# A change to a kernel

A Trainium2 kernel in raw Bass. Each change is traced through the code before it is run; then its result is given, and at the end why.

## The inputs

From the reference program:

~~~python
D_MODEL = 1024
BATCH = 1
SEQ = 256
DEPTH = 2
CHUNK = 64
HEAD_DIM = 64
N_SELF_HEADS = 12
N_DIFF_HEADS = 6
N_MEM_HEADS = 4
N_MEM = 256
SELF_WIDTH = N_SELF_HEADS * HEAD_DIM
MEM_WIDTH = N_MEM_HEADS * HEAD_DIM
IN_WIDTH = 3 * SELF_WIDTH + MEM_WIDTH
LEFT_CHUNKS = 8
BAND = (LEFT_CHUNKS + 1) * CHUNK
REL_CLIP = 128
N_REL = 2 * REL_CLIP + 1
Q_BLOCK = 128
D_FF = 2816
ROPE_THETA = 10000.0
EPS = 1e-6
NEG_INF = -1e30
N_MIXERS = 2
N_A_LAYERS = (DEPTH + 1) // 2
N_B_LAYERS = DEPTH // 2
DEPTH_2 = 1
N_MIXERS_2 = 3
N_LAYERS_A = len(range(0, DEPTH_2, N_MIXERS_2))
N_LAYERS_B = len(range(1, DEPTH_2, N_MIXERS_2))
N_LAYERS_C = len(range(2, DEPTH_2, N_MIXERS_2))
DEEPNORM_ALPHA = (2.0 * DEPTH_2) ** 0.25
DEEPNORM_BETA = (8.0 * DEPTH_2) ** -0.25
LN_EPS = 1e-5
A_HEADS = 8
A_HEAD_DIM = D_MODEL // A_HEADS
MOBA_BLOCK = 256
MOBA_TOPK = 3
MOBA_Q_CHUNK = 16
REL_BUCKETS = 32
REL_MAX_DIST = 128
B_GROUPS = 8
B_WIDTH = 2 * D_MODEL
B_CHUNK = 128
C_HEADS = 4
C_CHUNK = 64
def setup_inputs(seed=0):
    out = dict(first_inputs(seed))
    for name, value in second_inputs(seed + 1).items():
        if name != "x":
            out[name + "_2"] = value
    return out
def setup_inputs(seed=0):
    import zlib
    import numpy as np
    out = dict(_drawn_inputs(seed))
    spreads = {}
    factors = {'mem_norm': 6.696,
     'mem_q_norm': 8.0,
     'mem_k_norm': 8.0,
     'a_q_norm': 4.641,
     'a_k_norm': 6.18,
     'b_q_norm': 2.953,
     'b_k_norm': 2.827,
     'b_lambda_k1': 2.8,
     'b_lambda_k2': 2.752,
     'b_subln': 3.146,
     'moe_b_router_2': 2.833,
     'moe_b_gate_up_2': 8.0,
     'moe_b_down_2': 8.0}
    for name, (base, spread) in spreads.items():
        noise = np.random.default_rng([zlib.crc32(name.encode()), seed]).standard_normal(out[name].shape)
        drawn = base * np.exp(spread * noise) if base else spread * noise
        out[name] = __import__('jax').numpy.asarray(drawn.astype(out[name].dtype))
    for name, factor in factors.items():
        out[name] = (out[name] * factor).astype(out[name].dtype)
    return out
~~~

## The kernel

This version passes the check below. Parts that the changes do not touch are left out, as marked.

~~~python
from contextlib import ExitStack
import math
import numpy as np
import concourse.bass as bass
from concourse import mybir
F32 = mybir.dt.float32
F32R = mybir.dt.float32r
BF16 = mybir.dt.bfloat16
I32 = mybir.dt.int32
ALU = mybir.AluOpType
ACT = mybir.ActivationFunctionType
AX = mybir.AxisListType
P = 128
D = 1024
KT = D // P
TB = 2
S = TB * P
HD = 64
D_FF = 2816
SELF_W = 768
IN_W = 2560
IN_ORDER = (4, 0, 1, 2, 3)
# ... lines 23 to 44 left out
FFN_PAIRS = D_FF // 256
FFN_C = 3 * FFN_PAIRS
KV_C, IN_C, OUT_C = 2, 10, 4
LAYER_C = 2 * FFN_C + KV_C + IN_C + OUT_C
MOBA_IN_C = 12
# ... lines 50 to 59 left out
REL_W = 256
# ... lines 61 to 64 left out
def build(nc, a, out):
    with ExitStack() as ctx:
        sem = lambda name: ctx.enter_context(nc.semaphore(name))
        def sb(name, shape, dt=F32, stack=ctx):
            return stack.enter_context(nc.sbuf_tensor("sb_" + name, shape, dt))
# ... lines 70 to 77 left out
        nat, more_raw = nat_more[:, 0, :].rearrange("p (b d) -> p b d", b=TB), nat_more[:, 1, :]
# ... lines 79 to 94 left out
        chunk_mask = sb("chunk_mask", [P, REL_W], BF16)
        flip_bf = sb("flip_bf", [P, P], BF16)
# ... lines 97 to 105 stand in the diff
        y_lo = sb("y_lo", [P, 512], F32R, late)
        pick = sb("pick", [P, 2, TB, 4 * SLOTS], F32R, late)
        late.close()
        turned_rows = ExitStack()
        xT_hi = sb("xT_hi", [P, KT, S], F32R, turned_rows)
        xT_lo = sb("xT_lo", [P, KT, S], F32R, turned_rows)
# ... lines 112 to 122 left out
        prob = sb("prob", [P, 2, 4, S], stack=att)
        probT = sb("probT", [P, 4, TB, P], stack=att)
        sums = sb("sums", [P, TB, 32], stack=att)
        soft = sb("soft", [P, 2, 24], stack=att)
# ... lines 127 to 166 left out
        moe.close()
        turned_rows.close()
        halves = (slice(0, SLOTS), slice(SLOTS, P))
        ps = ctx.enter_context(nc.psum_tensor("ps", [P, 8, 512], F32))
# ... lines 171 to 176 stand in the diff
        hi_made, lo_made, chunk_used = sem("hi_made"), sem("lo_made"), sem("chunk_used")
        first_hi, first_lo = sem("first_hi"), sem("first_lo")
# ... lines 179 to 187 left out
        turned, turn_hi, turn_lo = sem("turned"), sem("turn_hi"), sem("turn_lo")
# ... lines 189 to 192 left out
        rel_loaded, ext_turned, ext_rows, ext_made, ext_copied, ext_stored, strip_loaded, strip_ready = (
            sem("rel_loaded"), sem("ext_turned"), sem("ext_rows"), sem("ext_made"), sem("ext_copied"),
            sem("ext_stored"), sem("strip_loaded"), sem("strip_ready"))
        mask_made = sem("mask_made")
        head_step, head_ms, head_std, heads_ready = (sem("head_step"), sem("head_ms"), sem("head_std"),
# ... lines 198 to 205 stand in the diff
        lam_step, lam_exp, trig_step, trig_sin, trig_gains = (sem("lam_step"), sem("lam_exp"), sem("trig_step"),
                                                              sem("trig_sin"), sem("trig_gains"))
# ... lines 208 to 234 left out
        c_out = lambda i: c_in(i) + IN_C
        c_ffn2 = lambda i: c_out(i) + OUT_C
        c_moba = 2 * LAYER_C
        c_moba_out = c_moba + MOBA_IN_C
# ... lines 239 to 241 left out
        loaded_no = lambda t, laps: 16 * (t // RING + 1) + 16 * laps
        g_kv, g_in, g_out = (lambda i: 8 * i), (lambda i: 8 * i + 1), (lambda i: 8 * i + 6)
# ... lines 244 to 251 stand in the diff
            groups = []
            if kind != "moba":
                groups = [dict(b=b, nk=TB, qk=[(12 + h // 2, 14 + h // 2, h % 2) for h in range(4)], bias=None,
                               dv=HD, v=("kvm", 256), o=SELF_W, n=4, diff=False) for b in range(TB)]
# ... lines 256 to 263 left out
            else:
                for b, h0 in order:
                    qk = [(h // 2, 6 + h // 2, h % 2) for h in range(h0, h0 + 4)]
                    if kind == "rel":
                        groups.append(dict(b=b, nk=b + 1, qk=qk, bias=(h0, 4), dv=HD, v=("pr", 2 * SELF_W + h0 * HD),
                                           o=h0 * HD, n=4, diff=False))
                    else:
# ... lines 271 to 276 stand in the diff
            return 3 * D if kind == "moba" else IN_W
        def pr_view(kind):
            w = pr_width(kind)
            return pr[:, 0:TB * w].rearrange("p (b w) -> p b w", b=TB)
        def head_squares(i):
            return (probT[:].rearrange("p a b c -> p (a b c)"), more_raw[:, 0:1024])[i]
# ... lines 283 to 285 left out
        def _(sp):
# ... lines 287 to 319 left out
            def load_strips(n, dst, h0, heads):
                for h in range(heads):
                    src = bass.AP(ext, (n * 12 + h0 + h) * 512, [[1, P], [1, REL_W]])
                    sp.dma_start(dst[:, h, :], src).then_inc(strip_loaded, 16)
            tok = lambda t: t.rearrange("(b p) d -> p b d", p=P)
            rows = lambda v, n: bass.AP(v.tensor, v.offset, [[0, P], [1, n]])
# ... lines 326 to 332 left out
            def small_loads():
# ... lines 334 to 337 left out
                for n, name in enumerate(("b_lambda_q1", "b_lambda_k1", "b_lambda_q2", "b_lambda_k2", "b_q_norm",
                                          "b_k_norm")):
                    sp.dma_start(bc[:, HD * n:HD * (n + 1)], rows(a[name][0], HD)).then_inc(small_loaded, 16)
                sp.dma_start(bc[:, 384:512], rows(a["b_subln"][0], P)).then_inc(small_loaded, 16)
                sp.dma_start(inv_row[:], rows(a["c_inv_freq"], 32)).then_inc(small_loaded, 16)
                with nc.allow_non_contiguous_dma(reason="256 positions, one per partition"):
                    sp.dma_start(pos_i[:], a["positions"][0].rearrange("(b p) -> p b", p=P)).then_inc(small_loaded, 16)
            for i in range(2):
# ... lines 346 to 350 left out
                product_chunks(c_kv(i), a["w_mem_kv"][i], (0,))
                product_chunks(c_in(i), a["w_in"][i], IN_ORDER[:2])
# ... lines 353 to 363 stand in the diff
            sp.wait_ge(o_made, u_moba)
            sp.dma_start(qk_flat[0:32, 0:2 * S], a["c_t5"]).then_inc(rel_loaded, 16)
# ... lines 366 to 368 left out
            load_strips(1, strip, 0, 8)
            product_chunks(c_moba + 4, a["a_w_in_2"][0], range(2, 6))
            product_chunks(c_moba_out, a["a_w_out_2"][0], range(2))
            def expert_chunk(part, e, j, t, laps=0):
# ... lines 373 to 377 left out
                if t >= RING or not isinstance(laps, int):
                    sp.wait_ge(chunk_used, used_no(t, laps) - RING)
                dst = slots[t % RING].rearrange("p (a n) -> p a n", a=4 if part == "down" else 2)
                sp.dma_start(dst, src).then_inc(slot_loaded[t % RING], 16)
            def last_loads(laps=0):
# ... lines 383 to 388 left out
                sp.wait_ge(chunk_used, used_no(t + 7, laps) - RING)
# ... lines 390 to 403 left out
            sp.wait_ge(o_made, u_moba + 4)
            sp.dma_start(masks[:], a["c_masks"]).then_inc(moe_loaded, 16)
            sp.dma_start(ln0[:, 0, :], rows(a["ln_g_2"][0, 0], D)).then_inc(moe_loaded, 16)
            sp.dma_start(ln0[:, 1, :], rows(a["ln_b_2"][0, 0], D)).then_inc(moe_loaded, 16)
# ... lines 408 to 414 stand in the diff
            sp.wait_ge(chunk_used, MOE_C0 - 1)
            expert_chunk("down", 0, 0, 5)
            sp.wait_ge(chunk_used, MOE_C0)
# ... lines 418 to 440 left out
            sp.wait_ge(chunk_used, ROUND_C * more + (MOE_C0 + ROUND_C - 2))
            for k, name in enumerate(("ln_g_2", "ln_b_2")):
                sp.dma_start(ln1[:, k, :], rows(a[name][0, 1], D)).then_inc(ln1_loaded, 16)
# ... lines 444 to 448 left out
        def _(pool):
# ... lines 450 to 452 left out
            for t in range(2):
# ... lines 454 to 459 left out
                for r in range(3):
                    if r:
                        pool.tensor_tensor(src, src, part, ALU.subtract).then_inc(bias_step, 1)
# ... lines 463 to 467 left out
                    last = pool.tensor_copy(bias_parts[32 * r:32 * r + 32, t * D:(t + 1) * D],
                                            part[32 * r:32 * r + 32, :])
                    if t < 1 or r < 2:
                        last.then_inc(bias_step, 1)
                        n += 1
                        pool.wait_ge(bias_step, n)
            last.then_inc(bias_made, 1)
            pool.wait_ge(flip_loaded, 16)
            pool.wait_ge(bias_made, 1)
            pool.tensor_copy(flip_bf[:], flip[:]).then_inc(mask_made, 1)
            pool.wait_ge(mask_made, 1)
            pool.memset(chunk_mask[:], 0.0).then_inc(mask_made, 1)
            pool.wait_ge(mask_made, 2)
            pool.memset(chunk_mask[64:P, 192:REL_W], NEG).then_inc(mask_made, 1)
            pool.wait_ge(strip_loaded, 16 * 8)
            pool.wait_ge(mask_made, 3)
            pool.memset(strip[64:P, :, 192:REL_W], NEG).then_inc(strip_ready, 1)
            pool.wait_ge(strip_loaded, 16 * 12)
            pool.memset(strip_b[64:P, :, 192:REL_W], NEG).then_inc(strip_ready, 1)
            pool.wait_ge(strip_ready, 2)
            pool.wait_ge(gcol_turned, 1)
            pool.tensor_scalar(grow[:], ident[:], ALPHA, None, ALU.mult).then_inc(scale_made, 1)
# ... lines 490 to 492 left out
        def _(sc):
            def cut(c, laps=0):
                sc.wait_ge(raw_loaded[c % RAW], 16 * (c // RAW + 1) + 16 * laps)
                if c >= CUT:
                    sc.wait_ge(chunk_used, c + 1 + LAP * laps - CUT)
                sc.activation(w_hi[:, c % CUT, :], raw[:, c % RAW, :], ACT.Copy).then_inc(hi_made, 1)
            def warm(func):
                sc.activation(stat[:, 12:13], stat[:, 14:15], func)
            def norm(n, t, src, ready=None):
                warm(ACT.Sqrt)
                if t:
                    sc.wait_ge(turned, 4 * t)
# ... lines 505 to 512 left out
            def turn(t, gain=None, base=0, part=range(4)):
                for q in part:
                    sc.wait_ge(turned, 4 * t + q + 1)
                    if gain is None:
                        sc.activation(xT_hi[:, 2 * q:2 * q + 2, :].rearrange("p a b -> p (a b)"), ps[:, q, :],
                                      ACT.Copy).then_inc(turn_hi, 1)
                    else:
                        for k in (2 * q, 2 * q + 1):
                            ins = sc.activation(xT_hi[:, k, :], ps[:, base + q, (k % 2) * S:(k % 2 + 1) * S],
                                                ACT.Identity, scale=gcol[:, gain + k:gain + k + 1])
                        ins.then_inc(turn_hi, 1)
# ... lines 524 to 547 left out
            def project(g0, c0, order, dst, during=None, heads_of=None, before_second=None, before_read=None):
                for n, col in enumerate(order):
                    g, c = g0 + n, c0 + 2 * n
                    late = heads_of is not None and n == 4
                    ahead = c + AHEAD < MOE_C0
                    if ahead and not late:
                        cut(c + AHEAD)
                    if n and heads_of is not None:
                        head_roots(heads_of, n)
                    if late:
                        cut(c + AHEAD)
                    if before_second:
                        before_second(n)
                    if ahead:
                        cut(c + 1 + AHEAD)
                    if during:
                        during()
                    if before_read:
                        before_read(n)
                    if dst is None:
                        continue
                    sc.wait_ge(chunk_used, c + 2)
                    bank = 4 + 2 * (g % 2)
                    ins = sc.activation(dst[:, :, 512 * col:512 * (col + 1)], ps[:, bank:bank + 2, :], ACT.Copy)
                    if heads_of is not None and 1 <= n <= 3:
                        sq = head_squares(heads_of).rearrange("p (b w) -> p b w", b=TB)
                        ins = sc.activation(sq, ps[:, bank:bank + 2, :], ACT.Square)
                    ins.then_inc(proj_read, 1)
# ... lines 576 to 589 left out
            def moba_keys():
                for t in range(8):
                    sc.wait_ge(qk_turned, 8 * 2 + 4 + t // 2 + 1)
                    sc.activation(qkT[:, 8 + t, :], ps[:, t // 2, (t % 2) * S:(t % 2 + 1) * S],
                                  ACT.Copy).then_inc(k_copied, 1)
            def sub_root(b):
# ... lines 596 to 601 stand in the diff
                    for h in range(4):
                        src = ps[:, 2 * p + h % 2, (h // 2) * S:(h // 2) * S + g["nk"] * P]
# ... lines 604 to 609 stand in the diff
                    if n_diff(groups, n) > 1:
                        sc.wait_ge(sub_squared, n_diff(groups, n) - 1)
                    h0, sq = g["o"] // P, ang[:].rearrange("p a b -> p (a b)")
                    for h in range(2):
                        ins = sc.activation(sq[:, h * P:(h + 1) * P], nat[:, g["b"], (h0 + h) * P:(h0 + h + 1) * P],
# ... lines 615 to 619 left out
                def remainder():
                    sc.wait_ge(ext_stored, 16)
                    if u0 == 0:
                        sc.wait_ge(heads_ready, 4)
                    for n in range(len(groups)):
                        g, u = groups[n], u0 + n
                        sc.wait_ge(probT_turned, u + 1)
                        if u:
                            sc.wait_ge(pv_done, u)
                        m = g["n"] * g["nk"] * P
                        sc.activation(probT[:].rearrange("p a b c -> p (a b c)")[:, 0:m],
                                      ps[:, 4:6, :].rearrange("p a b -> p (a b)")[:, 0:m],
# ... lines 632 to 643 stand in the diff
                        sub_root(0)
                return opening, remainder
# ... lines 646 to 656 left out
            def head_roots(i, n):
                s0 = head_sums(n)
                sc.wait_ge(head_ms, 4 * i + n)
                sc.activation(sums[:, :, s0:s0 + 8], sums[:, :, s0:s0 + 8], ACT.Sqrt).then_inc(head_std, 1)
# ... lines 661 to 673 left out
            for i in range(2):
                kind = ("rel", "diff")[i]
                rows = lambda n: [(x_updated, n + b) for b in range(TB)]
                norm(n_of(i, T_FFN1), t_of(i, T_FFN1), x, rows(3) if i else [(x_loaded, 16)] * TB)
                if i == 0:
# ... lines 679 to 681 left out
                    sc.activation(w_hi[:, 0, 0:CH // 2], raw[:, 0, 0:CH // 2], ACT.Copy).then_inc(first_hi, 1)
                    turn(0, gain0[T_FFN1], 0, range(1, 2))
                    sc.activation(w_hi[:, 0, CH // 2:CH], raw[:, 0, CH // 2:CH], ACT.Copy).then_inc(hi_made, 1)
# ... lines 685 to 693 left out
                sc.wait_ge(chunk_used, c_kv(i) + 2)
                sc.activation(kvm[:], ps[:, 0:2, :], ACT.Copy).then_inc(proj_read, 1)
                turn(t_of(i, T_MIX), gain0[T_MIX] + 8 * i, 2, range(2, 4))
                def later_tiles():
# ... lines 698 to 700 left out
                opening, remainder = attend(u_layer(i), attention_groups(kind), later_tiles, first_root if i == 1 else None)
                def between(n):
                    if n == 2:
                        tile_copies(i, kind, range(12, 16), 0)
                    elif n == 3:
                        opening()
                    elif n == 4:
# ... lines 708 to 714 stand in the diff
                ffn_phase(2 * i + 1, c_ffn2(i), (lambda_exps, nothing, nothing, sines) if i == 0 else ())
            turn(t_moba)
            opening, remainder = attend(u_moba, attention_groups("moba"))
# ... lines 718 to 724 stand in the diff
            first_layer_norm()
            turn(t_moe)
            for b in range(TB):
                sc.activation(xn_hi[:, b, :], x[:, b, :], ACT.Copy).then_inc(xn_hi_made, 1)
            sc.wait_ge(logits_done, 1)
            sc.activation(lgT[:], ps[0:2 * N_E, 0, 0:S], ACT.Copy).then_inc(logits_copied, 1)
            sc.wait_ge(shifted, TB)
            sc.activation(share[:], share[:], ACT.Exp).then_inc(route_exp, 1)
            def read_gate(t, laps):
                sc.wait_ge(chunk_used, used_no(t, laps))
                sc.activation(h_rows[:, 0, :], ps[:, 0, :], ACT.Copy).then_inc(gate_read, 1)
            def gate_rows(e, bank=3):
                sc.wait_ge(folded, 2 * e + 1)
                sc.activation(m_sig, ps[:, bank, :], ACT.Sigmoid, scale=SWIGLU_ALPHA).then_inc(m_sig_made, 1)
                sc.activation(m_g, ps[:, bank, :], ACT.Copy).then_inc(m_g_made, 1)
            def turned_picks(e, par):
                sc.wait_ge(pickT_turned, e + 1)
                sc.activation(pickT[:], ps[:, 3, 0:S], ACT.Copy)
                sc.activation(slot_gate[:, par:par + 1], ps[:, 3, S:S + 1], ACT.Copy).then_inc(pickT_made, 1)
            def outputs(e, par, t, laps):
                sc.wait_ge(pickT_made, e + 1)
                sc.wait_ge(chunk_used, used_no(t, laps))
# ... lines 747 to 786 left out
        def _(ve):
# ... lines 788 to 797 left out
            def turn(t, gain=None, base=0, part=range(4)):
                for q in part:
                    ve.wait_ge(turn_hi, 4 * t + q + 1)
                    hi = xT_hi[:, 2 * q:2 * q + 2, :].bitcast(F32)
                    if gain is None:
                        ve.tensor_tensor(xT_lo[:, 2 * q:2 * q + 2, :].rearrange("p a b -> p (a b)"), ps[:, q, :],
                                         hi.rearrange("p a b -> p (a b)"), ALU.subtract).then_inc(turn_lo, 1)
                    else:
                        for k in (2 * q, 2 * q + 1):
                            ins = ve.scalar_tensor_tensor(
                                out=xT_lo[:, k, :], in0=ps[:, base + q, (k % 2) * S:(k % 2 + 1) * S],
                                scalar=gcol[:, gain + k:gain + k + 1], in1=xT_hi[:, k, :].bitcast(F32),
                                op0=ALU.mult, op1=ALU.subtract)
                        ins.then_inc(turn_lo, 1)
# ... lines 812 to 843 left out
            def project(g0, c0, n_groups, add=None, heads_of=None, stats=None, before_heads=None, before_second=None,
                        after_cuts=None, outs_before=0):
                for n in range(n_groups):
                    g, c = g0 + n, c0 + 2 * n
                    late = heads_of is not None and n == 4
                    ahead = c + AHEAD < MOE_C0
                    if ahead and not late:
                        cut(c + AHEAD)
                    if before_heads:
                        before_heads(n)
                    if n and heads_of is not None:
                        head_norms(heads_of, n)
                    if late:
                        cut(c + AHEAD)
                    if before_second:
                        before_second(n)
                    if ahead:
                        cut(c + 1 + AHEAD)
                    if after_cuts:
                        after_cuts(n)
                    if add is None:
                        continue
                    bank = 4 + 2 * (g % 2)
                    if n == n_groups - 1:
                        for b in range(TB):
                            ve.wait_ge(*((out_half, outs_before + 1), (chunk_used, c + 2))[b])
                            cols = x[:, b, 512 * n:512 * (n + 1)]
                            ve.scalar_tensor_tensor(out=cols, in0=cols, scalar=add, in1=ps[:, bank + b, :], op0=ALU.mult,
                                                    op1=ALU.add).then_inc((out_added, proj_read)[b], 1)
                            if stats:
                                ve.wait_ge(*((out_added, outs_before + 1), (proj_read, g + 1))[b])
                                ve.bn_stats(row_stats[:, b, n, :], cols).then_inc(stats_made, 1)
                                stats(b)
                        continue
                    ve.wait_ge(chunk_used, c + 2)
                    cols = x[:, :, 512 * n:512 * (n + 1)]
                    ve.scalar_tensor_tensor(out=cols, in0=cols, scalar=add, in1=ps[:, bank:bank + 2, :],
                                            op0=ALU.mult, op1=ALU.add).then_inc(proj_read, 1)
                    if stats:
                        ve.wait_ge(proj_read, g + 1)
                        for b in range(TB):
                            ve.bn_stats(row_stats[:, b, n, :], x[:, b, 512 * n:512 * (n + 1)]).then_inc(stats_made, 1)
# ... lines 886 to 888 left out
            def head_norms(i, n):
# ... lines 890 to 895 left out
                col = IN_ORDER[n - 1]
                s0 = head_sums(n)
# ... lines 898 to 902 left out
                if n == 1:
                    if i == 0:
                        ve.wait_ge(ext_stored, 16)
                    for m, (src, c0, k, s1) in enumerate(spans):
                        rows = src[:, :, c0:c0 + k * HD]
# ... lines 908 to 917 left out
                for src, c0, k, s1 in spans:
                    rows = by_head(src[:, :, c0:c0 + k * HD], k)
                    over = sums[:, :, s1:s1 + k].unsqueeze(3).to_broadcast([P, TB, k, HD])
# ... lines 921 to 941 left out
            def moba_queries():
                for t in range(8):
                    ve.wait_ge(qk_turned, 8 * 2 + t // 2 + 1)
# ... lines 945 to 950 stand in the diff
                    s = ps[:, 2 * p:2 * p + 2, :].rearrange("p a (c k) -> p c a k", c=2)
                    for c in range(2):
                        ins = ve.tensor_reduce(soft[:, p, 2 * c:2 * c + 2], s[:, c, :, 0:g["nk"] * P], AX.X, ALU.max, negate=True)
                    ins.then_inc(max_made, 1)
                def follow(n):
                    g, u, p = groups[n], u0 + n, (u0 + n) % 2
                    ve.wait_ge(prob_made, u + 1)
                    if n >= 2:
# ... lines 959 to 964 stand in the diff
                            ve.tensor_scalar(soft[:, p, 12 + h:13 + h], soft[:, p, 9 + 2 * h:10 + 2 * h],
                                             lam[:, 5:6], None, ALU.mult).then_inc(mixed, 1)
                        ve.wait_ge(mixed, 6 * m - 4)
                        for h in range(2):
                            ve.tensor_scalar(prob[:, p, 2 * h + 1, keys], prob[:, p, 2 * h + 1, keys],
                                             soft[:, p, 12 + h:13 + h], None, ALU.mult).then_inc(mixed, 1)
                        ve.wait_ge(mixed, 6 * m - 2)
                        for h in range(2):
                            ve.scalar_tensor_tensor(out=prob[:, p, 2 * h, keys], in0=prob[:, p, 2 * h, keys],
                                                    scalar=soft[:, p, 8 + 2 * h:9 + 2 * h], in1=prob[:, p, 2 * h + 1, keys],
# ... lines 975 to 982 stand in the diff
                        ve.tensor_copy(dst, src).then_inc(o_made, 1)
                    else:
                        ve.tensor_tensor(heads(dst, k), heads(src, k),
                                         soft[:, p, 8:12].unsqueeze(2).to_broadcast([P, k, dv]), ALU.mult).then_inc(o_made, 1)
# ... lines 987 to 989 left out
                def remainder():
                    for n in range(len(groups) + 1):
                        if n < len(groups):
                            follow(n)
                        if n + 2 < len(groups):
                            lead(n + 2)
                        if n:
                            outputs(n - 1)
                            if groups[n - 1]["diff"] and n >= 7:
                                sub_norm(8 - n)
                return opening, remainder
            def sub_norm(b):
                ve.wait_ge(sub_squared, (6, 3)[b])
                ve.tensor_scalar(sums[:, b, 0:6], sums[:, b, 0:6], 1.0 / P, EPS, ALU.mult, ALU.add).then_inc(sub_ms, 1)
# ... lines 1004 to 1010 left out
                ins.then_inc(sub_normed, 1)
            def first_layer_norm(b):
# ... lines 1013 to 1020 left out
                def scaled(b):
# ... lines 1022 to 1097 left out
            def tables():
# ... lines 1099 to 1101 left out
                for t in range(2):
                    for b in range(TB):
                        ve.tensor_tensor(turn_by[:, t, b].rearrange("p w (h d) -> p (w h) d", h=2),
                                         bc[:, 4 * HD:6 * HD].rearrange("p (h d) -> p h d", h=4),
                                         trig[:, b, t, :].unsqueeze(1).to_broadcast([P, 4, 32]), ALU.mult).then_inc(trig_gains, 1)
            for i in range(2):
                kind = ("rel", "diff")[i]
                norm(n_of(i, T_FFN1), x)
                if i == 0:
                    turn(0, gain0[T_FFN1], 0, range(1))
                    ve.wait_ge(first_hi, 1)
                    ve.tensor_tensor(w_lo[:, 0, 0:CH // 2], raw[:, 0, 0:CH // 2], w_hi[:, 0, 0:CH // 2].bitcast(F32),
                                     ALU.subtract).then_inc(first_lo, 1)
                    turn(0, gain0[T_FFN1], 0, range(1, 2))
                    ve.wait_ge(hi_made, 1)
                    ve.tensor_tensor(w_lo[:, 0, CH // 2:CH], raw[:, 0, CH // 2:CH], w_hi[:, 0, CH // 2:CH].bitcast(F32),
                                     ALU.subtract).then_inc(lo_made, 1)
# ... lines 1119 to 1132 left out
                    ve.tensor_copy(row_by_distance(12), ps[0:12, 7, :]).then_inc(ext_copied, 1)
                turn(t_of(i, T_MIX), gain0[T_MIX] + 8 * i, 2)
# ... lines 1135 to 1141 stand in the diff
                ffn_phase(2 * i + 1, c_ffn2(i), (lambdas, turns, reduced, tables) if i == 0 else ())
            turn(t_moba)
# ... lines 1144 to 1146 left out
            ve.memset(row_by_distance(8)[:, S:512], NEG).then_inc(ext_copied, 1)
            opening, remainder = attend(u_moba, attention_groups("moba"))
# ... lines 1149 to 1155 stand in the diff
                    ve.wait_ge(wr_cut, 1)
                    ve.tensor_tensor(wr2[:, :, 1, :], wr[:], wr2[:, :, 0, :].bitcast(F32), ALU.subtract).then_inc(wr_ready, 1)
            project(g_moba_out, c_moba_out, 2, add=ALPHA, stats=first_layer_norm, outs_before=2, after_cuts=router_rest)
            turn(t_moe)
            for b in range(TB):
                ve.wait_ge(xn_hi_made, b + 1)
                ve.tensor_tensor(xn_lo[:, b, :], x[:, b, :], xn_hi[:, b, :].bitcast(F32), ALU.subtract).then_inc(xn_lo_made, 1)
# ... lines 1163 to 1169 left out
            def bias_rows(par, e_in_round):
                ve.tensor_tensor(sel[:, par, :, :], ones[0:96, 0:SLOTS].unsqueeze(1).to_broadcast([96, 4, SLOTS]),
                                 onehot96[:, bass.ds(e_in_round, 4)].unsqueeze(2).to_broadcast([96, 4, SLOTS]),
                                 ALU.mult).then_inc(sel_made, 1)
# ... lines 1174 to 1307 left out
        def _(pe):
# ... lines 1309 to 1318 left out
            def turn(src, ready, count, blocks=range(TB), last=TB - 1, base=0):
                for m, b in enumerate(blocks):
                    pe.wait_ge(ready, count + m)
                    for q in range(4):
                        for k in (2 * q, 2 * q + 1):
                            o = (k % 2) * S + b * P
                            ins = pe.transpose(ps[:, base + q, o:o + P], src[:, b, k * P:(k + 1) * P], ident[:])
                        if b == last:
                            ins.then_inc(turned, 1)
# ... lines 1328 to 1346 left out
            def ffn_out(c, slot, g, first=False, last=False, laps=0):
# ... lines 1348 to 1358 left out
                ins.then_inc(chunk_used, 1)
            def ffn_phase(f, c0, t, ahead=None):
                g0 = FFN_PAIRS * f
# ... lines 1362 to 1370 left out
                step(0, c0 + 5, 0, False, g0 + 2)
                with pe.Fori(1, (FFN_PAIRS - 1) // 2) as it:
                    for jj in range(2):
                        step(1 - jj, c0 + 2 + 3 * jj, it, False, 2 * it + (g0 + 1 + jj))
                if ahead:
# ... lines 1376 to 1382 stand in the diff
                        pe.wait_ge(proj_read, g - 1)
                    for h in range(2):
                        c = c0 + 2 * n + h
                        pe.wait_ge(lo_made, c + 1)
                        s = c % CUT
# ... lines 1388 to 1395 stand in the diff
                                            w_hi[:, s, w], w_lo[:, s, w], kk == 0, kk == KT - 1)
                            if half and (n, h, b) == (n_groups - 1, 1, 0):
                                ins.then_inc(out_half, 1)
                        ins.then_inc(chunk_used, 1)
                        if between:
                            between(n, h)
            def turn_tiles(kind, tiles):
                v = pr_view(kind)
                for tile in tiles:
# ... lines 1405 to 1414 left out
                        ins = pe.transpose(ps[:, t // 2, o:o + P], src, ident[:])
# ... lines 1416 to 1421 stand in the diff
                        pe.wait_ge(prob_made, u - 1)
                    if kind == "moba":
                        pe.wait_ge(strip_loaded, 16 * 20)
                    elif n >= 2:
# ... lines 1426 to 1431 left out
                    nk = g["nk"] * P
                    at = lambda h: ps[:, 2 * p + h % 2, (h // 2) * S:(h // 2) * S + nk]
                    for pair in ((0, 1), (2, 3)):
                        for h in pair:
                            qt, kt, half = g["qk"][h]
                            rows = slice(0, P) if half is None else slice(half * HD, (half + 1) * HD)
                            ins = pe.matmul(at(h), qkT[rows, qt, q0:q0 + P], qkT[rows, kt, 0:nk], start=True,
                                            stop=not g["bias"])
                        for h in pair:
                            if g["bias"]:
# ... lines 1442 to 1445 left out
                                else:
                                    row = strip[:, h0 + h, m0:m0 + nk] if h0 < 8 else strip_b[:, h, m0:m0 + nk]
                                    ins = pe.matmul(at(h), flip[:], row, start=False, stop=True)
                    ins.then_inc(scored, 1)
                def values(n):
# ... lines 1451 to 1456 stand in the diff
                        pe.wait_ge(probT_made, u)
                    for h in range(g["n"]):
                        row = 2 * h if g["diff"] else h
                        for k in range(g["nk"]):
                            col = (h * g["nk"] + k) * P
                            ins = pe.transpose(ps[:, 4 + col // 512, col % 512:col % 512 + P],
                                               prob[:, p, row, k * P:(k + 1) * P], ident[:])
                    ins.then_inc(probT_turned, 1)
                def outputs(n):
                    g, u, p = groups[n], u0 + n, (u0 + n) % 2
                    pe.wait_ge(probT_made, u + 1)
                    if n >= 2:
                        pe.wait_ge(o_made, u - 1)
# ... lines 1470 to 1475 stand in the diff
                            ins = pe.matmul(ps[:, 6 + p, h * dv:(h + 1) * dv],
                                            probT[:].rearrange("p a b c -> p (a b c)")[:, col:col + P],
                                            v[:, k, v0 + h * dv:v0 + (h + 1) * dv], start=k == 0,
                                            stop=k == g["nk"] - 1)
                    ins.then_inc(pv_done, 1)
                last = g_in(w) + 5 if w < 2 else g_moba + 6
                g_last_diff = groups[-1]["diff"]
# ... lines 1483 to 1486 left out
                def remainder(later_tiles=None, first_block=None):
                    for n in range(len(groups)):
                        if n == 0:
                            pe.wait_ge(proj_read, last - 1)
                        values(n)
                        if n == 0:
                            if later_tiles:
                                later_tiles()
                            pe.wait_ge(proj_read, last)
                        if n and n + 3 < len(groups):
# ... lines 1497 to 1504 stand in the diff
                            scores(3)
                    if g_last_diff:
                        first_block()
                return opening, remainder
# ... lines 1509 to 1513 left out
            for i in range(2):
# ... lines 1515 to 1542 left out
                opening, remainder = attend(u_layer(i), attention_groups(kind), kind, i)
                def between(n, h):
# ... lines 1545 to 1550 left out
                    elif (n, h) == (4, 0):
                        pe.wait_ge(heads_ready, 4 * i + 3)
                        pe.wait_ge(prob_made, u_layer(i) + 2)
                        turn_tiles(kind, range(8))
                def later_tiles():
# ... lines 1556 to 1567 stand in the diff
                ffn_phase(2 * i + 1, c_ffn2(i), t_of(i, T_FFN2))
            turn(x, x_updated, 7)
# ... lines 1570 to 1573 left out
            opening, remainder = attend(u_moba, attention_groups("moba"), "moba", 2)
            def between(n, h):
# ... lines 1576 to 1578 left out
                elif (n, h) == (4, 0):
                    pe.wait_ge(proj_read, g_moba + 4)
                    pe.wait_ge(q_copied, 8)
                    turn_tiles("moba", range(8, 16))
                elif (n, h) == (4, 1):
# ... lines 1584 to 1592 stand in the diff
            pe.wait_ge(turn_lo, 4 * t_moe + 1)
            for k in range(KT):
                turned_tile(t_moe, k)
                w = wr2[:, k, :, :].rearrange("p a e -> p (a e)")
                pe.matmul(ps[0:2 * N_E, 0, 0:S], w, xT_hi[:, k, :], start=k == 0, stop=False)
# ... lines 1598 to 1836 left out
~~~

## The check

Each version is built for the chip and then run in the instruction-level simulator with its race detector on. The run must end, and the outputs must be finite and agree with the reference within bounds. A version can fail by a data race, a semaphore race, a deadlock, NaN or inf, wrong values, a read of memory that it has not written, or a refusal by the build. The simulator fills memory that was never written with NaN and refuses most reads of bytes that still belong to an earlier tile. The race detector takes semaphore waits and drains, with what follows from them, as order. Queue order serves between TensorE's matmuls and transposes, except in the row-tile case below; on another engine it does not order a compute instruction's write after an earlier compute instruction's read, whatever the distance. It also counts as data races, when nothing orders them, two engines on one PSUM bank and 32-partition quadrant, reads included; two matmuls from different row tiles of one tiling mode into one bank and quadrant; and two Pool instructions in which different Q7 cores both read or both write the same 16 partitions, the cores being counted from each operand's start partition. A wait on an engine's compute instruction covers its earlier compute instructions. Most reads of SBUF or PSUM bytes last written under another tensor's name are refused, padding included.

## Change 1, to the kernel above

~~~diff
--- before.py
+++ after.py
@@ -97,9 +97,6 @@
         turn_by = bt[:, 512:1024].rearrange("p (t b w d) -> p t b w d", t=2, b=TB, w=2)
         row_stats = sb("row_stats", [P, TB, 2, 6])
         mean_var = sb("mean_var", [P, TB, 2])
-        early = ExitStack()
-        strip_b = sb("strip_b", [P, 4, REL_W], stack=early)
-        early.close()
         late = ExitStack()
         down_bias = sb("down_bias", [N_E, D], stack=late)
         y_hi = sb("y_hi", [P, 512], F32R, late)
@@ -171,6 +168,7 @@
         qk_flat = qkT[:].rearrange("p a b -> p (a b)")
         rel_rows = probT[:].rearrange("p a b c -> p (a b c)")
         strip = more_raw.rearrange("p (h w) -> p h w", h=8)
+        strip_b = nat[:, 0, :].rearrange("p (h w) -> p h w", h=4)
         mem = prob[:].rearrange("p a b c -> p (a b c)").rearrange("p (b d) -> p b d", b=TB)
         ext = nc.dram_tensor("ext", (3, 12, 512), F32)
         raw_loaded = [sem(f"raw_loaded{i}") for i in range(RAW)]
@@ -198,8 +196,8 @@
                                                      sem("heads_ready"))
         qk_turned, tiles_copied, q_copied, k_copied = (sem("qk_turned"), sem("tiles_copied"), sem("q_copied"),
                                                        sem("k_copied"))
-        scored, max_made, prob_made, total_read, mixed, probT_turned, probT_made, pv_done, o_made = (
-            sem("scored"), sem("max_made"), sem("prob_made"), sem("total_read"),
+        scored, max_made, prob_made, scaled, o_hi, total_read, mixed, probT_turned, probT_made, pv_done, o_made = (
+            sem("scored"), sem("max_made"), sem("prob_made"), sem("scaled"), sem("o_hi"), sem("total_read"),
             sem("mixed"), sem("probT_turned"), sem("probT_made"), sem("pv_done"), sem("o_made"))
         sub_step, sub_ms, sub_std, sub_normed = sem("sub_step"), sem("sub_ms"), sem("sub_std"), sem("sub_normed")
         sub_squared = sem("sub_squared")
@@ -244,8 +242,8 @@
         g_moba, g_moba_out = 16, 22
         u_layer, u_moba = (lambda i: 8 * i), 16
         T_FFN1, T_MEM, T_MIX, T_O, T_FFN2 = range(5)
-        t_of = lambda i, which: 5 * i + which
-        t_moba, t_moba_o, t_moe = 10, 11, 12
+        t_of = lambda i, which: 4 * i + which - (i == 0 and which == T_FFN2)
+        t_moba, t_moe = 9, 10
         n_of = lambda i, which: 4 * i + (which if which < 3 else 3)
         gain0 = {T_FFN1: 0, T_MEM: 16, T_MIX: 32, T_FFN2: 48}
         def attention_groups(kind):
@@ -271,6 +269,9 @@
                         groups.append(dict(b=b, nk=b + 1, qk=qk, bias=(0, 1), dv=2 * HD, v=("pr", 2 * SELF_W + h0 * HD),
                                            o=h0 * HD, n=2, diff=True))
             return groups
+        def turned_outputs(t, u, g):
+            tile, n = g["o"] // P, g["n"] * g["dv"] // P
+            return t[:, tile:tile + n, g["b"] * P:(g["b"] + 1) * P]
         def head_sums(n):
             return 24 if n == 1 else 8 * IN_ORDER[n - 1]
         def pr_width(kind):
@@ -353,11 +354,11 @@
                 if i == 0:
                     store_rows(0, 12)
                     load_strips(0, strip, 0, 8)
+                    sp.wait_ge(turned, 4 * t_of(0, T_MIX) + 4)
+                    load_strips(0, strip_b, 8, 4)
                 product_chunks(c_in(i) + 4, a["w_in"][i], IN_ORDER[2:])
                 product_chunks(c_out(i), a["w_out"][i], range(2))
                 if i == 0:
-                    sp.wait_ge(chunk_used, c_out(0))
-                    load_strips(0, strip_b, 8, 4)
                     sp.wait_ge(o_made, u_layer(1))
                     sp.dma_start(mem, tok(a["mem"][0])).then_inc(mem_loaded, 16)
                 ffn_chunks(c_ffn2(i), a["ffn2_w_gate"][i], a["ffn2_w_up"][i], a["ffn2_w_down"][i])
@@ -408,7 +409,6 @@
             sp.dma_start(wr[:], a["moe_w_router_2"][0].rearrange("(k p) e -> p k e", p=P)).then_inc(moe_loaded, 16)
             sp.dma_start(lg_row[:], rows(a["moe_b_router_2"][0], N_E)).then_inc(moe_loaded, 16)
             expert_chunk("gate_up", 0, 2, 2)
-            sp.wait_ge(turned, 4 * t_moba_o + 4)
             expert_chunk("gate_up", 0, 3, 3)
             sp.wait_ge(lo_made, MOE_C0)
             expert_chunk("gate_up", 1, 0, 4)
@@ -596,6 +596,7 @@
                 sc.wait_ge(sub_ms, 2 - b)
                 sc.activation(sums[:, b, 0:6], sums[:, b, 0:6], ACT.Sqrt).then_inc(sub_std, 1)
             def attend(u0, groups, later_tiles=None, ending=None):
+                turned_out = not groups[-1]["diff"]
                 def exps(n):
                     g, u, p = groups[n], u0 + n, (u0 + n) % 2
                     sc.wait_ge(max_made, u + 1)
@@ -604,6 +605,11 @@
                         ins = sc.activation(prob[:, p, h, 0:g["nk"] * P], src, ACT.Exp, bias=soft[:, p, h:h + 1],
                                             accum_out=soft[:, p, 4 + h:5 + h])
                     ins.then_inc(prob_made, 1)
+                def output_parts(n):
+                    g, u, p = groups[n], u0 + n, (u0 + n) % 2
+                    sc.wait_ge(pv_done, u + 1)
+                    src = ps[:, 6 + p, 0:g["n"] * g["dv"]].rearrange("p (t q) -> p t q", q=P)
+                    sc.activation(turned_outputs(xT_hi, u, g), src, ACT.Copy).then_inc(o_hi, 1)
                 def squares(n):
                     g, u = groups[n], u0 + n
                     sc.wait_ge(o_made, u + 1)
@@ -632,12 +638,16 @@
                                       ACT.Copy).then_inc(probT_made, 1)
                         if n == 0 and later_tiles:
                             later_tiles()
+                        if n and turned_out:
+                            output_parts(n - 1)
                         if n + 2 < len(groups):
                             exps(n + 2)
                         elif n + 2 == len(groups) and ending:
                             ending()
                         if n and groups[n - 1]["diff"]:
                             squares(n - 1)
+                    if turned_out:
+                        output_parts(len(groups) - 1)
                     if groups[-1]["diff"]:
                         sub_root(1)
                         squares(len(groups) - 1)
@@ -708,7 +718,8 @@
                         tile_copies(i, kind, range(8), 2)
                 project(g_in(i), c_in(i), IN_ORDER, pr_view("rel"), heads_of=i, before_read=between)
                 remainder()
-                turn(t_of(i, T_O))
+                if i == 1:
+                    turn(t_of(i, T_O))
                 project(g_out(i), c_out(i), range(2), None)
                 norm(n_of(i, T_FFN2), t_of(i, T_FFN2), x, ((out_added, i + 1), (proj_read, g_out(i) + 2)))
                 turn(t_of(i, T_FFN2), gain0[T_FFN2] + 8 * i)
@@ -718,7 +729,6 @@
             project(g_moba, c_moba, range(6), pr_view("moba"), before_read=lambda n: moba_keys() if n == 4 else None,
                     before_second=lambda n: opening() if n == 5 else None)
             remainder()
-            turn(t_moba_o)
             project(g_moba_out, c_moba_out, range(2), None)
             sc.wait_ge(moe_loaded, MOE_LOADS)
             sc.activation(wr2[:, :, 0, :], wr[:], ACT.Copy).then_inc(wr_cut, 1)
@@ -945,6 +955,7 @@
                     ve.tensor_scalar(qkT[:, t, :], ps[:, t // 2, (t % 2) * S:(t % 2 + 1) * S], P ** -0.5, None,
                                      ALU.mult).then_inc(q_copied, 1)
             def attend(u0, groups):
+                turned_out, s0 = not groups[-1]["diff"], 8 if u0 == u_moba else 0
                 def lead(n):
                     g, u, p = groups[n], u0 + n, (u0 + n) % 2
                     ve.wait_ge(scored, u + 1)
@@ -959,6 +970,10 @@
                         ve.wait_ge(o_made, u - 1)
                     ve.reciprocal(soft[:, p, 8:12], soft[:, p, 4:8]).then_inc(total_read, 1)
                     ve.wait_ge(total_read, u + 1)
+                    if turned_out:
+                        rows = prob[:, p, :, 0:g["nk"] * P]
+                        over = soft[:, p, 8:12].unsqueeze(2).to_broadcast([P, 4, g["nk"] * P])
+                        ve.tensor_tensor(rows, rows, over, ALU.mult).then_inc(scaled, 1)
                     if g["diff"]:
                         m, keys = n_diff(groups, n), slice(0, g["nk"] * P)
                         for h in range(2):
@@ -975,8 +990,14 @@
                                                     op0=ALU.mult, op1=ALU.subtract).then_inc(mixed, 1)
                 def outputs(n):
                     g, u, p = groups[n], u0 + n, (u0 + n) % 2
+                    k, dv = g["n"], g["dv"]
+                    if turned_out:
+                        ve.wait_ge(o_hi, s0 + n + 1)
+                        src = ps[:, 6 + p, 0:k * dv].rearrange("p (t q) -> p t q", q=P)
+                        ve.tensor_tensor(turned_outputs(xT_lo, u, g), src, turned_outputs(xT_hi, u, g).bitcast(F32),
+                                         ALU.subtract).then_inc(o_made, 1)
+                        return
                     ve.wait_ge(pv_done, u + 1)
-                    k, dv = g["n"], g["dv"]
                     dst = nat[:, g["b"], g["o"]:g["o"] + k * dv]
                     src = ps[:, 6 + p, 0:k * dv]
                     if g["diff"]:
@@ -1135,7 +1156,8 @@
                 opening, remainder = attend(u_layer(i), attention_groups(kind))
                 project(g_in(i), c_in(i), 5, heads_of=i, before_heads=lambda n: opening() if n == 3 else None)
                 remainder()
-                turn(t_of(i, T_O))
+                if i == 1:
+                    turn(t_of(i, T_O))
                 project(g_out(i), c_out(i), 2, add=1.0, outs_before=i)
                 norm(n_of(i, T_FFN2), x)
                 turn(t_of(i, T_FFN2), gain0[T_FFN2] + 8 * i)
@@ -1149,7 +1171,6 @@
             project(g_moba, c_moba, 6, before_second=lambda n: opening() if n == 5 else None,
                     after_cuts=lambda n: moba_queries() if n == 2 else None)
             remainder()
-            turn(t_moba_o)
             def router_rest(n):
                 if n == 1:
                     ve.wait_ge(moe_loaded, MOE_LOADS)
@@ -1376,7 +1397,7 @@
                     pe.wait_ge(act_made, g0 + FFN_PAIRS)
                     ahead()
                 ffn_out(c0 + FFN_C - 1, 0, g0 + FFN_PAIRS - 1, last=True)
-            def project(g0, c0, n_groups, t, between=None, bank0=4, half=False):
+            def project(g0, c0, n_groups, t, between=None, bank0=4, half=False, rows=None):
                 for n in range(n_groups):
                     g = g0 + n
                     if g >= 2:
@@ -1388,8 +1409,10 @@
                         for b in range(TB):
                             for k in range(4):
                                 kk = 4 * h + k
-                                if n == 0 and b == 0:
+                                if n == 0 and b == 0 and rows is None:
                                     turned_tile(t, kk)
+                                elif n == 0 and b == 0 and k == 0:
+                                    pe.wait_ge(o_made, rows[h])
                                 w = slice(k * 512, (k + 1) * 512)
                                 l = slice(b * P, (b + 1) * P)
                                 ins = three(ps[:, bank0 + 2 * (g % 2) + b, :], xT_hi[:, kk, l], xT_lo[:, kk, l],
@@ -1416,6 +1439,7 @@
                     if t % 2:
                         ins.then_inc(qk_turned, 1)
             def attend(u0, groups, kind, w):
+                turned_out, s0 = not groups[-1]["diff"], 8 if u0 == u_moba else 0
                 def scores(n):
                     g, u, p = groups[n], u0 + n, (u0 + n) % 2
                     if n >= 2:
@@ -1451,6 +1475,8 @@
                     g, u, p = groups[n], u0 + n, (u0 + n) % 2
                     if g["diff"]:
                         pe.wait_ge(mixed, 6 * n_diff(groups, n))
+                    elif turned_out:
+                        pe.wait_ge(scaled, s0 + n + 1)
                     else:
                         pe.wait_ge(prob_made, u + 1)
                     if n:
@@ -1470,6 +1496,19 @@
                     where, v0 = g["v"]
                     v = kvm if where == "kvm" else pr_view(kind)
                     dv = g["dv"]
+                    if turned_out:
+                        side = P // dv
+                        for t in range(g["n"] // side):
+                            for k in range(g["nk"]):
+                                for j in range(side):
+                                    h = side * t + j
+                                    col = (h * g["nk"] + k) * P
+                                    ins = pe.matmul(ps[j * dv:(j + 1) * dv, 6 + p, t * P:(t + 1) * P],
+                                                    v[:, k, v0 + h * dv:v0 + (h + 1) * dv],
+                                                    probT[:].rearrange("p a b c -> p (a b c)")[:, col:col + P],
+                                                    start=k == 0, stop=k == g["nk"] - 1)
+                        ins.then_inc(pv_done, 1)
+                        return
                     for h in range(g["n"]):
                         for k in range(g["nk"]):
                             col = (h * g["nk"] + k) * P
@@ -1497,8 +1536,6 @@
                             scores(n + 3)
                         if n == len(groups) - 1:
                             pe.wait_ge(prob_made, u0 + len(groups))
-                            if not g_last_diff:
-                                first_block()
                         outputs(n)
                         if n == 0:
                             scores(2)
@@ -1556,12 +1593,15 @@
                     pe.wait_ge(heads_ready, 4 * i + 4)
                     pe.wait_ge(tiles_copied, 16 * i + 12)
                     turn_tiles(kind, range(8, 12))
-                rows_made = (o_made, u_layer(i) + 7) if i == 0 else (sub_normed, 1)
                 project(g_in(i), c_in(i), 5, t_of(i, T_MIX), between)
-                remainder(later_tiles, lambda: turn(nat, *rows_made, (1,), last=0))
-                pe.wait_ge(o_made, u_layer(i) + 8)
-                turn(nat, rows_made[0], rows_made[1] + 1, (0,), last=0)
-                project(g_out(i), c_out(i), 2, t_of(i, T_O), half=True)
+                if i == 0:
+                    remainder(later_tiles)
+                    project(g_out(i), c_out(i), 2, None, half=True, rows=(u_layer(0) + 6, u_layer(0) + 8))
+                else:
+                    remainder(later_tiles, lambda: turn(nat, sub_normed, 1, (1,), last=0))
+                    pe.wait_ge(o_made, u_layer(1) + 8)
+                    turn(nat, sub_normed, 2, (0,), last=0)
+                    project(g_out(i), c_out(i), 2, t_of(i, T_O), half=True)
                 keep_busy(NORM_FILL, 3)
                 turn(nat, normed, TB * n_of(i, T_FFN2) + 1)
                 pe.wait_ge(proj_read, g_out(i) + 2)
@@ -1584,9 +1624,8 @@
                     pe.wait_ge(k_copied, 8)
                     opening()
             project(g_moba, c_moba, 6, t_moba, between)
-            remainder(None, lambda: turn(nat, o_made, u_moba + 2, (1,), last=0))
-            turn(nat, o_made, u_moba + 4, (0,), last=0)
-            project(g_moba_out, c_moba_out, 2, t_moba_o, half=True)
+            remainder()
+            project(g_moba_out, c_moba_out, 2, None, half=True, rows=(u_moba + 3, u_moba + 4))
             keep_busy(NORM_FILL, 3)
             turn(x, ln_rows, 1)
             pe.wait_ge(wr_ready, 1)
~~~

### Trace

1. The hunks, in order.
 - `strip_b` leaves its own SBUF tensor and becomes `nat[:, 0, :]` seen as 4 x 256.
 - Semaphores `scaled` and `o_hi` are new.
 - `t_of`, `t_moba`, `t_moe` are renumbered, and `turned_outputs` is added.
 - SP loads `strip_b` after `turned >= 4*t_of(0, T_MIX)+4`. The old wait on `chunk_used` and the wait before `expert_chunk("gate_up", 0, 3, 3)` go.
 - ScalarE gets `output_parts` (PSUM bank 6+p to `xT_hi`). T_O turns go for layer 0 and moba.
 - VectorE scales `prob` in `follow` and writes `xT_lo` in `outputs`.
 - TensorE: `project(rows=)`, `values` waits on `scaled`, `outputs` multiplies with operands swapped, and `first_block` goes for those layers.

2. Turn counts. Layer 0 gives t = 0, 1, 2 and T_FFN2 = 4-1 = 3. Layer 1 gives 4, 5, 6, 7, 8; moba is 9, moe 10. TensorE turns drop exactly layer 0's T_O and moba's T_O, and ScalarE and VectorE drop the same two. `turned` therefore reaches 12 after T_MIX and 16 after FFN2 of layer 0, and `turn_hi`, `turn_lo` follow. In layer 1, b=1 is turned with `last=0` and no increment, then b=0 increments four times. The counts agree.

3. Algebra of the new product. `probT` holds keys on partitions and queries on columns. `v[:, k, 64 columns]` is stationary and K is 128, so the output is [64 features, 128 queries]. For rel, side = 2 and t = 0, 1; head 2t+j lands at partitions 64j..64j+63 and columns 128t..128t+127. With o = 256 the tiles are 2 and 3, which matches feature 256+64h+d. For memory groups o = 768 gives tiles 6 and 7. For moba dv = 128, side = 1, and o = 512 gives tiles 4..7. Block b picks columns b*128. The mapping is right.

4. Do interleaved groups spoil each other's accumulation? For t = 0 the order is k0j0 start, k0j1 start, k1j0, k1j1. The Trainium skill (PSUM) gives the zero region as bank x written quadrants: j0 covers quadrants 0-1 and j1 covers 2-3. The t = 1 starts clear only bits after t = 0 has ended, so data stays. All are K = 128, so no different row tiles arise.

5. Normalisation now comes before PV. `follow` waits `prob_made` u+1 and `total_read` u+1, then multiplies all four rows by `soft[:, p, 8:12]`. `values(n)` waits `scaled` s0+n+1: layer 0 uses 1..8, the diff layer adds none, and moba with s0 = 8 uses 9..12. Can the next reciprocal overwrite `soft[8:12]` while it is read? For n >= 2 it waits `o_made` u-1, an increment by a VectorE instruction issued after the scaling of group n-2. ScalarE rewrites `prob` slot p in `exps(n+2)` only after `probT_turned` u+1. That closes both. The name `scaled` is also a nested function, but inside `first_layer_norm` only.

6. Output hand-over and banks. TensorE `pv_done` u+1, ScalarE copy with `o_hi`, VectorE waits `o_hi` s0+n+1 and then subtracts, giving `o_made`. ScalarE and VectorE thus read bank 6+p in turn. TensorE reuses it for n+2 after `o_made` u-1. Layer 0 `o_hi` ends at 8 and moba at 12. `xT_hi` still feeds the input projection: its reads precede PV on TensorE, so `pv_done` covers them.

7. Can the three engines wait in a circle? Middle trip n = 3: TensorE `values(3)` needs `scaled` 4. VectorE `follow(3)` needs `o_made` 2, hence `outputs(1)`, which needs `o_hi` 2. ScalarE gives that in its trip n = 2, before `exps(4)`, once `pv_done` 2 has come from TensorE trip 1. `exps(4)` needs `lead(4)`, hence `scores(4)`, issued in TensorE trip 1. Last trip: the final `output_parts(7)` needs `pv_done` 8, from TensorE `outputs(7)`. No cycle appears.

8. Output projection. Layer 0 reads tiles 0-3 after `o_made` 6 and 4-7 after 8; moba after u_moba+3 and +4. The `order` line is left out. The old waits (b=1 complete at 7, b=0 at 8; moba b=1 at +2) and the late `strip_b` (heads 8-11) agree with heads 8-11 last in rel and blocks outermost in moba, which makes tiles 0-3 complete at 6 and at 3. Banks 4-5 are free since `outputs` waited for the last `probT_made`; banks 6-7 are first written after the `o_made` wait of h = 1.

9. `strip_b` in `nat`. The T_MIX transposes are the last visible readers of `nat`, and `turned >= 12` covers them. The rel outputs no longer write `nat`. The FFN2 norm writes it after `out_added`, which follows `out_half` and so all scores. All views share one tensor name. Scratch use in the unprinted part of `head_norms` cannot be judged.

10. Does the SP wait stall loading? T_MIX transposes need no chunk past c_in+3, and those up to it are already issued; `store_rows` presumably depends on the VectorE `ext_copied` printed directly before the same turn. No visible cycle.

11. `strip_loaded`: Pool waits 16*8 for `strip`, while four `strip_b` DMAs may now be in flight on the same semaphore. The Trainium skill (DMA) warns that a later DMA's increments can fill an earlier DMA's count. Does the change create this? Formerly `chunk_used >= c_out(0)` stood before them; no printed line ties that count to Pool's wait either, since scores with bias come after that projection. The printed code therefore had the same logical gap, only wider in time. Some doubt stays open here.

12. The removed expert wait protected `nat` readers in the moba turn; those readers are gone, and SP has already waited `o_made` u_moba+4.

13. Weighing: arithmetic, counts and banks close. The riskiest new access is the `strip_b` load into `nat`, closed for data by `turned >= 12`; the shared `strip_loaded` count is the main possible fault, a semaphore race. The forecast leans to a pass.

Verdict before the run: it passes the check (chance of passing: 62 in 100).

### Result

The version failed with a semaphore race.

~~~text
SemaphoreRace: Pool (I-1301) waits for semaphore $147 strip_loaded >= 128, which can be met by SP (I-161) (incremented it to 16), SP (I-162) (incremented it to 32), SP (I-163) (incremented it to 48), SP (I-164) (incremented it to 64), SP (I-165) (incremented it to 80), SP (I-166) (incremented it to 96), SP (I-167) (incremented it to 112), SP (I-168) (incremented it to 128) and also by SP (I-165) (incremented it to 80), SP (I-166) (incremented it to 96), SP (I-167) (incremented it to 112), SP (I-168) (incremented it to 128), SP (I-170) (incremented it to 144), SP (I-171) (incremented it to 160), SP (I-172) (incremented it to 176), SP (I-173) (incremented it to 192): on hardware the wait may pass after either.
~~~

## Trying a fix

Step 11 found this fault: Pool's wait `strip_loaded >= 128` can count SP I-170 to I-173, the four `strip_b` loads, for I-161 to I-164. Dropping SP's `chunk_used` wait set it off. Those four must follow the first eight increments; one SP wait between the calls supplies that.

~~~diff
--- before.py
+++ after.py
@@ -356,4 +356,5 @@
                     load_strips(0, strip, 0, 8)
                     sp.wait_ge(turned, 4 * t_of(0, T_MIX) + 4)
+                    sp.wait_ge(strip_loaded, 16 * 8)
                     load_strips(0, strip_b, 8, 4)
                 product_chunks(c_in(i) + 4, a["w_in"][i], IN_ORDER[2:])
~~~

The last four loads now start only after all eight `strip` loads have landed, so 128 has one meaning. SP waits only for its own issued DMAs, so no circle arises, and the counts 192 and 320 stay. What remains is a fault the first one hid: a left-out use of `nat` as scratch beside the early load, or a left-out wait in `scores` that does not fit. Printed readers look covered, so a pass is more likely. Chance of passing: 77 in 100.

The patched version passed the check.

The run confirms that the one added SP wait removes the race and that no other fault shows in the simulator; the patched version was not run on a chip. It cures the fault and keeps the whole change. It gives up the overlap between the eight `strip` loads and the four `strip_b` loads, and SP also issues its later `w_in` chunks behind the wait. A separate semaphore for `strip_b` would be another place to mend; the waits for `16 * 12` and `16 * 20` would then have to be recounted.

## Why change 1 failed

Among DMAs on one semaphore, a wait for at least a count allows an uncounted increment only if it is ordered after the wait, or after the increments that the wait counted. The check's message applies that rule, and the Trainium skill's DMA page agrees: DMAs in flight together on one semaphore can fill each other's count.

A chip can be harmed too (not run). Pool may pass early and write NEG into `strip[64:P, :, 192:REL_W]`, after which a late strip DMA overwrites it. `strip_ready` would also have risen early.

In the passing kernel `sp.wait_ge(chunk_used, c_out(0))` stood before the four loads. What ordered that count after the eight landings, or after Pool's wait, is not in the printed lines.

The trace in hindsight. Step 11 reached the fault and let it go: "The printed code therefore had the same logical gap, only wider in time." It assumed that an order not printed did not exist. The earlier kernel had passed a check that reports such gaps, and the diff deleted the wait for `chunk_used >= c_out(0)`, a much later point than `turned >= 12`.

The question to settle was whether the new wait orders the first eight landings before the next four issues. No printed line on the way to the T_MIX transposes waits on `strip_loaded` or `strip_ready`, while Pool's `16 * 8` was left unchanged with twelve DMAs behind it. Left-out lines could still have held such an order, but with the DMA page's warning, which the step cited, a semaphore race was the forecast that the printed lines supported.

Step 9 closed the same move for data in `nat` only, and the patched version's pass agrees with that part. Step 13 named the shared count as the main possible fault and still ranked it below a pass.

To carry over. When a change issues DMAs earlier on a semaphore that other DMAs already increment, check each wait for a partial count: the later group must not be issued until the earlier group has landed or the wait has passed, and a wait chosen to protect the destination buffer need not give that order.
